# A change to a kernel

A Trainium2 kernel in raw Bass. Each change is traced through the code before it is run; then its result is given, and at the end why.

## The inputs

From the reference program:

~~~python
D_MODEL = 1024
BATCH = 1
SEQ = 256
DEPTH = 2
GRID_W = 64
CTX_LEN = 256
N_EVEN = (DEPTH + 1) // 2
N_ODD = DEPTH // 2
N_MOD = 6
NORM_EPS = 1e-6
ROPE_BASE = 10000.0
Q_BLOCK = 128
NEG_INF = -1e30
A_GROUPS = 4
A_GROUP_DIM = 128
A_WIDTH = A_GROUPS * A_GROUP_DIM
CHUNK = 128
B_HEADS = 4
B_HEAD_DIM = 64
B_WIDTH = B_HEADS * 2 * B_HEAD_DIM
EVEN_IN = 2 * A_WIDTH + 3 * B_WIDTH
C_HEADS = 8
C_HEAD_DIM = 64
C_WIDTH = C_HEADS * C_HEAD_DIM
WIN_H = 8
WIN_W = 16
D_HEADS = 4
D_NOPE = 64
D_ROPE = 32
D_VDIM = 128
Q_LORA = 256
KV_LORA = 128
D_WIDTH = D_HEADS * D_VDIM
ODD_IN = 3 * C_WIDTH + Q_LORA + KV_LORA + D_ROPE
MIX_WIDTH = A_WIDTH + B_WIDTH
D_FF = 2816
N_EXPERTS = 8
TOP_K = 2
D_FF_EXPERT = 3584
kernel_name = 'hybrid_diffusion_trunk'
~~~

The reference program's inputs, by name, type and shape:

~~~text
x: float32 [1, 256, 1024]
c: float32 [1, 1024]
ctx: float32 [1, 256, 1024]
c_ctx: float32 [1024]
w_mod: float32 [2, 1024, 6144]
b_mod: float32 [2, 6144]
norm_g: float32 [2, 4, 1024]
ev_w_in: float32 [1, 1024, 2560]
ev_w_out: float32 [1, 1024, 1024]
sgu_w: float32 [1, 4, 128, 128]
sgu_b: float32 [1, 4, 128]
sgu_g: float32 [1, 512]
diff_lq1: float32 [1, 64]
diff_lk1: float32 [1, 64]
diff_lq2: float32 [1, 64]
diff_lk2: float32 [1, 64]
diff_subln_g: float32 [1, 128]
ffn_w1: float32 [1, 1024, 2816]
ffn_w3: float32 [1, 1024, 2816]
ffn_w2: float32 [1, 2816, 1024]
od_w_in: float32 [1, 1024, 1952]
od_w_out: float32 [1, 1024, 1024]
na_rpb: float32 [1, 8, 15, 31]
mla_gq: float32 [1, 256]
mla_w_uq: float32 [1, 256, 384]
mla_gkv: float32 [1, 128]
mla_w_ukv: float32 [1, 128, 768]
router_w: float32 [1, 1024, 8]
moe_w1: float32 [1, 8, 1024, 3584]
moe_w3: float32 [1, 8, 1024, 3584]
moe_w2: float32 [1, 8, 3584, 1024]
~~~

## The kernel

This version passes the check below. Parts that the changes do not touch are left out, as marked.

~~~python
import math
import numpy as np
import concourse.bass as bass
from concourse import mybir
from contextlib import ExitStack
F32 = mybir.dt.float32
F32R = mybir.dt.float32r
I32 = mybir.dt.int32
U32 = mybir.dt.uint32
ALU = mybir.AluOpType
ACT = mybir.ActivationFunctionType
AX = mybir.AxisListType.X
P = 128
D = 1024
KT = D // P
CTX = 256
TOK = 512
# ... lines 18 to 27 left out
OD_IN = 1952
FF = 2816
FT = FF // P
NE = 8
FFE = 3584
JE = FFE // 512
UNIT = 2048
NRAW = 6
NSPLIT = 2
NSP_E = 3
# ... lines 38 to 44 stand in the diff
    i = np.arange(P)
# ... lines 46 to 56 left out
    start = np.clip(q - WIN_W // 2, 0, GRID - WIN_W)
# ... lines 58 to 63 stand in the diff
        inv = (1.0 / (np.float32(10000.0) ** (np.arange(n, dtype=np.float32) / np.float32(n)))).astype(np.float32)
# ... lines 65 to 72 left out
    return c, tab.reshape(P, 4 * SEQ)
# ... lines 74 to 106 stand in the diff
    for j in range(1, JE):
        order += [("a", j), ("b", j), ("d", j - 1)]
    return order + [("d", JE - 1)]
ORDER = expert_order()
NU = 2 * len(ORDER)
def trunk(nc, w, out):
    ctx = ExitStack()
    with ctx:
        def sb(name, shape, dt=F32):
            return ctx.enter_context(nc.sbuf_tensor(name, shape, dt))
        sems = {}
        def S(name):
            if name not in sems:
                sems[name] = ctx.enter_context(nc.semaphore(name))
            return sems[name]
        RAW = sb("raw_weights", [P, NRAW, UNIT])
        SPH = sb("split_high", [P, NSPLIT, UNIT], F32R)
        SPL = sb("split_low", [P, NSPLIT, UNIT], F32R)
        X = sb("residual", [P, KT, TOK])
        HH = sb("h_high", [P, KT, TOK], F32R)
        HL = sb("h_low", [P, KT, TOK], F32R)
        Y = sb("y", [P, KT, TOK])
        CON = sb("constants", [P, C_ALL])
        TAB = sb("angles", [P, 4, SEQ])
        IDR = sb("ident_r", [P, P], F32R)
# ... lines 132 to 137 stand in the diff
        OVS = ExitStack()
# ... lines 139 to 145 left out
        PS = [ctx.enter_context(nc.psum_tensor(f"bank{i}", [P, 512], F32)) for i in range(8)]
        ident, ones = CON[:, C_ID:C_ID + P], CON[:, C_ONE:C_ONE + P]
# ... lines 148 to 157 left out
        PB = Y[:, 0:4, :]
# ... lines 159 to 163 left out
        G = ov(0, FT * 512, FT, 512)
# ... lines 165 to 171 left out
        UNITS = weight_units(w)
# ... lines 173 to 182 stand in the diff
            elif kind == "latent":
                latent_at = r
                release.append(("mla_full", 12))
            else:
# ... lines 187 to 194 stand in the diff
            g = u % NSP_E
            if g < NSPLIT:
                return SPH[:, g, :], SPL[:, g, :]
# ... lines 198 to 202 left out
        def norm(name, nt, src, width, dim, ready, scratch=(SQ, RS)):
# ... lines 204 to 208 left out
        N = {
            "n0": norm("n0", KT, xs(0), TOK, D, ("x_in", lambda t: t + 1)),
            "n1": norm("n1", KT, ys(0), TOK, D, ("y_evac0", lambda t: t + 1)),
            "n2": norm("n2", KT, xs(0), TOK, D, ("n1_res", lambda t: t + 1)),
            "n3": norm("n3", KT, ys(0), TOK, D, ("ffn_evac", lambda t: KT)),
            "n4": norm("n4", KT, xs(0), TOK, D, ("n3_res", lambda t: t + 1)),
# ... lines 215 to 226 left out
        for i, name in enumerate(NORMS):
            N[name]["tiles_before"], N[name]["index"] = tiles, i
# ... lines 229 to 250 stand in the diff
            ins.then_inc(S("vector_step"), 1)
            dve.wait_ge(S("vector_step"), own_steps[0])
        def dve_rstd(dve, n):
            dve.wait_ge(*norm_root(n["name"]))
# ... lines 255 to 258 left out
        def dve_modulate(dve, n, c0, full=False):
            nt, wd = n["nt"], n["width"]
# ... lines 261 to 263 left out
                dve.tensor_tensor(TMP[:, t % 2, :wd], n["src"](t), RS[:, :wd], ALU.mult)\
# ... lines 265 to 274 left out
        def act_modulate(act, n, l, which, c0, full=False):
            a, sh = mod_vectors(l, which)
            nt, wd = n["nt"], n["width"]
# ... lines 278 to 289 left out
        def dve_residual(dve, n, l, which, c0):
            gg = VEC[:, l, 2 * which + 1]
            nt, wd = n["nt"], n["width"]
            def tmp(t):
                dve.tensor_tensor(TMP[:, t % 2, :wd], n["src"](t), RS[:, :wd], ALU.mult)\
# ... lines 295 to 307 left out
        def act_split(act, s):
            r = split_at[s]
            act.wait_ge(S(f"raw{r % NRAW}"), need[r])
            if s >= NSPLIT:
                act.wait_ge(*unit_used(s - NSPLIT))
            act.activation(SPH[:, s % NSPLIT, :], raw_of(r), ACT.Copy).then_inc(S("split_high_done"), 1)
        def dve_split(dve, s):
# ... lines 315 to 330 stand in the diff
            for j in range(2):
                if free[j] is not None:
                    pe.wait_ge(*free[j])
                parts = 1 if kind == "f" else 2
                for q in range(parts):
                    for k in range(KT):
                        if hready is not None and j == 0 and q == 0:
                            pe.wait_ge(S(hready), k + 1)
                        if kind == "f":
                            a = slice(256 * k + offs[j], 256 * k + offs[j] + P)
                            m = three(pe, banks[j][:, :TOK - c0], hi[:, a], lo[:, a], HH[:, k, c0:TOK],
                                      HL[:, k, c0:TOK], k == 0, k == KT - 1)
                        else:
                            tt = 2 * j + q
                            a, b = slice(P * tt, P * tt + P), slice(256 * k, 256 * k + 256)
                            m = three(pe, banks[j][:, 256 * q:256 * q + 256], HH[:, k, a], HL[:, k, a],
                                      hi[:, b], lo[:, b], k == 0, k == KT - 1)
# ... lines 348 to 371 stand in the diff
            return dve.scalar_tensor_tensor(VEC[:, l, which], MOD[:, l, m:m + 8, :], plus_one, g, ALU.add, ALU.mult)
        att0 = []
# ... lines 374 to 396 left out
        def pe_attention(pe, a, units, between=None):
            for i in range(len(units) + 2):
                if i < len(units):
                    u = units[i]
                    if i >= 2:
                        pe.wait_ge(S(f"exp{a}"), i - 1)
                    for m in range(len(u["q"])):
                        last = pe.matmul(PS[2 * (i % 2) + m][:, :P * u["nk"]], u["q"][m], u["k"][m],
                                         start=True, stop=True)
                    last.then_inc(S(f"scores{a}"), 1)
                if between is not None:
                    between(i)
                if 1 <= i <= len(units):
                    u = units[i - 1]
                    pe.wait_ge(S(f"prob{a}"), i)
                    if i >= 2:
                        pe.wait_ge(S(f"pt{a}"), i - 1)
                    for kt in range(u["nk"]):
                        last = pe.transpose(PS[4][:, P * kt:P * kt + P], PB[:, 2 * ((i - 1) % 2), P * kt:P * kt + P],
                                            ident)
                    last.then_inc(S(f"ptrans{a}"), 1)
                if i >= 2:
                    u = units[i - 2]
                    pe.wait_ge(S(f"pt{a}"), i - 1)
                    if i >= 3:
                        pe.wait_ge(S(f"o_evac{a}"), i - 2)
                    for kt in range(u["nk"]):
                        last = pe.matmul(PS[5][u["o"], :P], u["v"][kt], PT[:, i % 2, P * kt:P * kt + P],
                                         start=(kt == 0), stop=(kt == u["nk"] - 1))
                    last.then_inc(S(f"o{a}"), 1)
        def act_attention(act, a, units):
            for i in range(len(units) + 2):
                if i < len(units):
# ... lines 430 to 434 left out
                    for m in range(len(u["q"])):
                        src = PB[:, 2 * (i % 2), :n] if u["bias"] else PS[2 * (i % 2) + m][:, :n]
# ... lines 437 to 519 left out
        def dve_rope(dve, l):
            for i, (x, r, c, s) in enumerate(ropes(l)):
# ... lines 522 to 529 left out
                dve.tensor_tensor(x, t1, t2, ALU.add).then_inc(S(f"roped{l}"), 1)
        block = ctx.enter_context(nc.Block())
        @block.sync
        def _(sp):
            sp.dma_start(CON[:, :], w["consts"]).then_inc(S("consts_in"), 16)
# ... lines 535 to 544 left out
            sp.dma_start(OV[V_SUB:V_SUB + 1, P:2 * P], w["diff_subln_g"]).then_inc(S("rows_in"), 16)
# ... lines 546 to 552 stand in the diff
                        dst = dst.rearrange("p (k n) -> p k n", k=shape[0])
                    sp.dma_start(dst, src).then_inc(S(f"raw{r % NRAW}"), 16)
            def expert_load(b, e, u):
                kind, j = ORDER[u // 2]
                i = u % 2
                if kind == "d":
                    src = w["moe_w2"][0][e].rearrange("(k p) n -> p k n", p=P)[:, 4 * j + 2 * i:4 * j + 2 * i + 2, :]
                    dst = RAW[:, u % NRAW, :].rearrange("p (k n) -> p k n", k=2)
                else:
                    m = w["moe_w1" if kind == "a" else "moe_w3"][0][e].rearrange("(k p) n -> p k n", p=P)
                    src = m[:, 4 * i:4 * i + 4, 512 * j:512 * j + 512]
                    dst = RAW[:, u % NRAW, :].rearrange("p (k n) -> p k n", k=4)
                sp.dma_start(dst, src).then_inc(S(f"eraw{u % NRAW}"), 16)
            def experts(b):
                g0 = b * NE * NU
                for u in range(NRAW):
                    if b == 0:
                        sem, v = release[len(UNITS) - NRAW + (u - len(UNITS)) % NRAW]
# ... lines 571 to 583 left out
            for r in range(len(UNITS)):
                if r >= NRAW:
                    sem, v = release[r - NRAW]
# ... lines 587 to 598 left out
        def _(pool):
            pool.dma_start(Y[:, 0:4, :].rearrange("p (t f) n -> p t (f n)", t=2),
                           w["ctx"][0].rearrange("(t p) d -> p t d", p=P)).then_inc(S("tokens_in"), 16)
            pool.dma_start(Y[:, 4:8, :].rearrange("p (t f) n -> p t (f n)", t=2),
                           w["x"][0].rearrange("(t p) d -> p t d", p=P)).then_inc(S("tokens_in"), 16)
            for i, k in enumerate(("diff_lq1", "diff_lk1", "diff_lq2", "diff_lk2")):
# ... lines 605 to 612 stand in the diff
                if i >= 2:
# ... lines 614 to 626 left out
                pool.tensor_tensor(b, b, neg, ALU.add).then_inc(S("bias_ready"), 1)
        @block.scalar
        def _(act):
            act.wait_ge(S("consts_in"), 16)
            act.activation(IDR[:, :], ident, ACT.Copy).then_inc(S("ident_r"), 1)
# ... lines 632 to 650 stand in the diff
                    elif s < 4:
# ... lines 652 to 654 left out
                    elif s < 8:
                        act.activation(QK[:, 2 * (s - 4) + j, :], b[:, :], ACT.Copy).then_inc(S("ev_evac"), 1)
# ... lines 657 to 664 left out
            for g in range(4):
# ... lines 666 to 672 stand in the diff
                    act.wait_ge(S("squares_used"), N[f"sub{h - 2}"]["tiles_before"] + 1)
                act_squares(act, n)
                act_root(act, n)
# ... lines 676 to 715 stand in the diff
            act_squares(act, N["n3"])
            act_root(act, N["n3"])
# ... lines 718 to 728 stand in the diff
                    elif s < 4:
                        act.activation(KC[:, 2 * (s - 2) + j, :], b[:, :], ACT.Copy).then_inc(S("od_evac"), 1)
# ... lines 731 to 734 left out
                    elif s == 6:
                        act.activation(CQ[:, j, :], b[:, :SEQ], ACT.Copy).then_inc(S("od_evac"), 1)
                    elif j == 0:
                        act.activation(CKV, b[:, :], ACT.Copy).then_inc(S("od_evac"), 1)
# ... lines 739 to 745 left out
            for i in range(12):
                act.wait_ge(S("mla_full"), i + 1)
                b = PS[i % 2]
                if i < 4:
                    act.activation(QD[0:96, i, :], b[0:96, :SEQ], ACT.Copy).then_inc(S("mla_evac"), 1)
                elif i < 8:
# ... lines 752 to 765 stand in the diff
            act_squares(act, N["n6"])
            act_root(act, N["n6"])
            act_modulate(act, N["n6"], 1, 1, 256, full=True)
            for i in range(4):
                act.wait_ge(S("htok_full"), i + 1)
                t, f = i // 2, i % 2
                act.activation(HTH[:, t, 512 * f:512 * f + 512], PS[i][:, :], ACT.Copy).then_inc(S("htok_high"), 1)
            act.wait_ge(S("top_diff"), 1)
            act.activation(RT[:, 64:66], RT[:, 66:68], ACT.Exp).then_inc(S("top_exp"), 1)
            def experts(b):
                g0 = b * NE * NU
                for i in range(4):
                    act.wait_ge(S("pt_full"), 4 * b + i + 1)
                    act.activation(MPT[:, 2 * i:2 * i + 2, :], PS[i][:, :].rearrange("p (e n) -> p e n", e=2),
                                   ACT.Copy).then_inc(S("mpt_done"), 1)
# ... lines 781 to 789 left out
                with act.Fori(0, NE) as e:
                    for i, (kind, j) in enumerate(ORDER):
# ... lines 792 to 798 left out
                        kind, j = ORDER[i - 1]
# ... lines 800 to 810 left out
                    for c in range(2):
                        act.wait_ge(S("yg"), e * 2 + (2 * NE * b + c + 1))
                        act.activation(YEH[:, 512 * c:512 * c + 512],
                                       YG[:, 2 * c:2 * c + 2, :].rearrange("p a n -> p a n") if False else
                                       YG[:, 2 * c:2 * c + 2, :], ACT.Copy).then_inc(S("ye_high"), 1)
# ... lines 816 to 821 left out
            for i in range(4):
                act.wait_ge(S("out_full"), i + 1)
                act.activation(OUTT[:, i // 2, 512 * (i % 2):512 * (i % 2) + 512], PS[i][:, :], ACT.Copy)\
# ... lines 825 to 830 stand in the diff
            dve.tensor_copy(BM[:, :], PS[0][:, 0:96]).then_inc(S("cols_done"), 1)
# ... lines 832 to 845 left out
            for f in range(KT):
                dve.wait_ge(S("x_full"), f + 1)
# ... lines 848 to 862 stand in the diff
                        last = dve.bn_stats(Y[:, 5, 8 * t:8 * t + 6], SV[:, t, :])
# ... lines 864 to 869 left out
                if s == 5:
                    dve.wait_ge(S("sgu_std"), 1)
                    link(dve, dve.reciprocal(SM[:, 40:44], SM[:, 36:40]))
                    for t in range(TT):
# ... lines 874 to 888 stand in the diff
                if g >= 2:
                    dve.wait_ge(S("sgu_out"), g - 1)
                bias = SBB[:, P * g:P * g + P].rearrange("p (o n) -> p o n", o=1).to_broadcast([P, TT, P])
# ... lines 892 to 897 left out
                dve.wait_ge(S("sgu_high"), g + 1)
# ... lines 899 to 905 stand in the diff
                dve.scalar_tensor_tensor(OUN[:, h, :], OUN[:, h, :], SM[:, 24:25], n["rs"], ALU.mult, ALU.mult)\
                   .then_inc(S("sub_out"), 1)
            for h in range(4):
# ... lines 909 to 948 stand in the diff
            dve_rstd(dve, N["n3"])
            dve.wait_ge(S("ffn_evac"), 8)
            dve_residual(dve, N["n3"], 0, 1, 0)
# ... lines 952 to 959 stand in the diff
                for t in range(tiles):
# ... lines 961 to 970 stand in the diff
# ... lines 971 to 982 left out
            dve.wait_ge(S("direct_used"), len(direct_at))
# ... lines 984 to 1023 left out
            def experts(b):
# ... lines 1025 to 1048 left out
                with dve.Fori(0, NE) as e:
                    for i, (kind, j) in enumerate(ORDER):
# ... lines 1051 to 1057 left out
                        kind, j = ORDER[i - 1]
# ... lines 1059 to 1096 left out
        def _(pe):
            pe.wait_ge(S("consts_in"), 16)
            pe.wait_ge(S("rows_in"), 8 * 16)
            pe.transpose(PS[0][:, 0:96], OV[0:96, 0:P], CON[0:96, C_ID:C_ID + 96]).then_inc(S("cols_full"), 1)
# ... lines 1101 to 1104 left out
            for f in range(KT):
                if f >= 2:
                    pe.wait_ge(S("x_in"), f - 1)
                for t in range(TT):
                    c = f * P
                    src = Y[:, 2 * t:2 * t + 2, :].rearrange("p f n -> p (f n)")[:, c:c + P]
                    last = pe.transpose(PS[f % 2][:, P * t:P * t + P], src, ident)
                last.then_inc(S("x_full"), 1)
            pe.wait_ge(S("raw0"), need[0])
# ... lines 1114 to 1131 stand in the diff
            pe.wait_ge(S("ev_evac"), 20)
            for g in range(4):
# ... lines 1134 to 1137 left out
                                     start=True, stop=True)
# ... lines 1139 to 1170 stand in the diff
                    k = 2 * d + r
                    pe.wait_ge(S("gk_low"), k + 1)
                    for m in range(8):
                        a = slice(D * r + P * m, D * r + P * m + P)
                        last = three(pe, PS[m][:, :], hi[:, a], lo[:, a], HH[:, k % 4, :], HL[:, k % 4, :],
                                     k == 0, k == FT - 1)
                    last.then_inc(S("gk_used"), 1)
            pe.wait_ge(S("ffn_evac"), 8)
# ... lines 1179 to 1192 stand in the diff
            for i in range(12):
                if i == 0:
                    pe.wait_ge(S("latent"), 1)
                if i == 4:
                    pe.wait_ge(S("latent"), 2)
# ... lines 1198 to 1213 left out
# ... lines 1214 to 1224 stand in the diff
            r = direct_at[-1]
            pe.wait_ge(S(f"raw{r % NRAW}"), need[r])
            rw = raw_of(r)[:, 0:64].rearrange("p (k n) -> p k n", k=KT)
            pe.wait_ge(S("n6_h"), KT)
# ... lines 1229 to 1232 left out
            last.then_inc(S("direct_used"), 1)
# ... lines 1234 to 1250 left out
            def experts(b):
# ... lines 1252 to 1283 left out
                def up(e, i, xkind, j):
# ... lines 1285 to 1297 left out
                def turn(e, j):
# ... lines 1299 to 1302 left out
                    for k in range(4):
                        src = g[:, k // 2, P * (k % 2):P * (k % 2) + P]
                        last = pe.transpose(PS[6][:, P * k:P * k + P], src, ident)
                    last.then_inc(S("gt_full"), 1)
                def down(e, i, j):
# ... lines 1308 to 1361 left out
            for i in range(4):
                pe.wait_ge(S("n7_res"), 4 * (i % 2) + 4)
                for k in range(4):
                    src = X[:, 4 * (i % 2) + k, CTX + P * (i // 2):CTX + P * (i // 2) + P]
# ... lines 1366 to 1386 left out
~~~

## The check

Each version is built for the chip and then run in the instruction-level simulator with its race detector on. The run must end, and the outputs must be finite and agree with the reference within bounds. A version can fail by a data race, a semaphore race, a deadlock, NaN or inf, wrong values, a read of memory that it has not written, or a refusal by the build. The simulator fills memory that was never written with NaN and refuses most reads of bytes that still belong to an earlier tile. The race detector takes semaphore waits and drains, with what follows from them, as order. Queue order serves between TensorE's matmuls and transposes, except in the row-tile case below; on another engine it does not order a compute instruction's write after an earlier compute instruction's read, whatever the distance. It also counts as data races, when nothing orders them, two engines on one PSUM bank and 32-partition quadrant, reads included; two matmuls from different row tiles of one tiling mode into one bank and quadrant; and two Pool instructions in which different Q7 cores both read or both write the same 16 partitions, the cores being counted from each operand's start partition. A wait on an engine's compute instruction covers its earlier compute instructions. Most reads of SBUF or PSUM bytes last written under another tensor's name are refused, padding included.

## Change 1, to the kernel above

~~~diff
--- before.py
+++ after.py
@@ -38,7 +38,8 @@
 CAP = 128
 LAM_INIT = 0.8 - 0.6 * math.exp(-0.3 * 0)
 C_ID, C_ONE, C_R0, C_R1, C_TRI, C_IOTA, C_MASK, C_NEG = 0, 128, 256, 384, 480, 608, 736, 800
-C_ALL = 864
+C_SEL = 864
+C_ALL = 896
 V_NG, V_C, V_GQ, V_GKV, V_SUB, V_SG, V_ALL = 0, 64, 80, 82, 83, 84, 88
 def constants():
     c = np.zeros((P, C_ALL), np.float32)
@@ -58,6 +59,8 @@
     inside = (k[None, :] >= start[:, None]) & (k[None, :] < start[:, None] + WIN_W)
     c[:, C_MASK:C_MASK + GRID] = inside
     c[:, C_NEG:C_NEG + GRID] = np.where(inside, 0.0, -1e30)
+    for r in range(64):
+        c[r, C_SEL + 2 * (r % 16) + (r // 16) % 2] = 1.0
     t = np.arange(SEQ)
     def angles(dim):
         n = dim // 4
@@ -74,33 +77,28 @@
 def weight_units(w):
     def cols(m, c0, n=256):
         return [(0, (KT, n), m.rearrange("(k p) n -> p k n", p=P)[:, :, c0:c0 + n])]
-    def mod(l, m):
-        return "direct", cols(w["w_mod"][l], 256 * m)
-    units = [("direct", [(0, (4, P), w["sgu_w"][0].rearrange("g p q -> p g q"))])]
-    units += [mod(0, m) for m in range(8)]
+    def mods(l, m0, m1):
+        return [("split", f"mod{l}", cols(w["w_mod"][l], 256 * m)) for m in range(m0, m1)]
+    units = [("direct", "sgu", [(0, (4, P), w["sgu_w"][0].rearrange("g p q -> p g q"))])]
+    units += mods(0, 0, 8)
     for s in range(10):
-        units.append(("split", cols(w["ev_w_in"][0], 256 * s)))
-        if s < 8:
-            units += [mod(0, 8 + 2 * s), mod(0, 9 + 2 * s)]
-    units += [mod(1, m) for m in range(24)]
-    units += [("split", cols(w["ev_w_out"][0], 256 * s)) for s in range(4)]
+        units.append(("split", "ev", cols(w["ev_w_in"][0], 256 * s)))
+        units += mods(0, 8 + 2 * s, min(10 + 2 * s, 24))
+    units += [("split", "evo", cols(w["ev_w_out"][0], 256 * s)) for s in range(4)]
     for s in range(FT // 2):
-        units += [("split", cols(w["ffn_w1"][0], 256 * s)), ("split", cols(w["ffn_w3"][0], 256 * s))]
+        units += [("split", "up", cols(w["ffn_w1"][0], 256 * s)), ("split", "up", cols(w["ffn_w3"][0], 256 * s))]
+        units += mods(1, s, min(s + 1, 8))
     down = w["ffn_w2"][0].rearrange("(k p) n -> p k n", p=P)
-    units += [("split", [(0, (2, D), down[:, 2 * s:2 * s + 2, :])]) for s in range(FT // 2)]
+    units += [("split", "down", [(0, (2, D), down[:, 2 * s:2 * s + 2, :])]) for s in range(FT // 2)]
     od = w["od_w_in"][0]
-    units += [("split", cols(od, 256 * s)) for s in range(7)]
-    units.append(("split", cols(od, OD_IN - 256)))
-    units.append(("latent", [(0, (2, 384), w["mla_w_uq"][0].rearrange("(k p) n -> p k n", p=P)),
-                             (768, (768,), w["mla_w_ukv"][0])]))
-    units += [("split", cols(w["od_w_out"][0], 256 * s)) for s in range(4)]
-    units.append(("direct", [(0, (KT, NE), w["router_w"][0].rearrange("(k p) n -> p k n", p=P))]))
+    for s in range(8):
+        units.append(("split", "od", cols(od, min(256 * s, OD_IN - 256))))
+        units += mods(1, 8 + 2 * s, 10 + 2 * s)
+    units.append(("latent", "latent", [(0, (2, 384), w["mla_w_uq"][0].rearrange("(k p) n -> p k n", p=P)),
+                                       (768, (768,), w["mla_w_ukv"][0])]))
+    units += [("split", "odo", cols(w["od_w_out"][0], 256 * s)) for s in range(4)]
+    units.append(("direct", "router", [(0, (KT, NE), w["router_w"][0].rearrange("(k p) n -> p k n", p=P))]))
     return units
-S_EV, S_EVO = 0, 10
-S_UP, S_DOWN = S_EVO + 4, S_EVO + 4 + FT
-S_OD = S_DOWN + FT // 2
-S_ODO = S_OD + 8
-S_END = S_ODO + 4
 NORMS = ["n0", "sub0", "sub1", "sub2", "sub3", "n1", "n2", "n3", "n4", "cq", "ckv", "n5", "n6", "n7"]
 def expert_order():
     order = [("a", 0), ("b", 0)]
@@ -132,6 +130,9 @@
         BM = sb("b_mod_cols", [P, 96])
         VC = sb("vector_cols", [P, V_ALL])
         SC = sb("silu_c", [P, KT, 2])
+        SCR = sb("silu_c_halves", [P, 4 * KT + P], F32R)
+        MROW = sb("mod_row_buffers", [36, 512])
+        MT = sb("mod_tiles", [64, 2, P])
         MOD = sb("modulation", [P, 2, 48, 2])
         VEC = sb("affine", [P, 2, 4, KT, 2])
         SM = sb("small", [P, 64])
@@ -173,10 +174,15 @@
         need, count = [], [0] * NRAW
         release, ns, nd = [], 0, 0
         split_at, direct_at = [], []
-        for r, (kind, parts) in enumerate(UNITS):
+        of = {}
+        full_after = []
+        for r, (kind, stage, parts) in enumerate(UNITS):
             count[r % NRAW] += 16 * len(parts)
             need.append(count[r % NRAW])
             if kind == "split":
+                of.setdefault(stage, []).append(ns)
+                full_after.append((full_after[-1] if ns else 0)
+                                  + (0 if stage == "down" else 1 if stage[:3] == "mod" else 2))
                 ns += 1
                 split_at.append(r)
                 release.append(("split_low_done", ns))
@@ -187,8 +193,16 @@
                 nd += 1
                 direct_at.append(r)
                 release.append(("direct_used", nd))
-        assert ns == S_END
-        raw_base = list(count)
+        stage_of = [UNITS[r][1] for r in split_at]
+        def run(stage):
+            s, last, out_, i = of[stage][0], of[stage][-1], [], 0
+            while s <= last or (s < ns and stage_of[s][:3] == "mod"):
+                mod = stage_of[s][:3] == "mod"
+                out_.append((s, None if mod else i))
+                i += not mod
+                s += 1
+            return out_
+        mod_index = {s: i for i, s in enumerate(of["mod0"] + of["mod1"])}
         def raw_of(r):
             return RAW[:, r % NRAW, :]
         def esplit(u):
@@ -229,22 +243,25 @@
             tiles += N[name]["nt"]
         def norm_root(name):
             return S("norm_root"), N[name]["index"] + 1
+        def act_square(act, n, t):
+            act.wait_ge(S(n["ready"][0]), n["ready"][1](t))
+            if t >= 2:
+                act.wait_ge(S("squares_used"), n["tiles_before"] + t - 1)
+            act.activation(n["sq"][:, t % 2, :n["width"]], n["src"](t), ACT.Square).then_inc(S("squares"), 1)
         def act_squares(act, n):
             for t in range(n["nt"]):
-                act.wait_ge(S(n["ready"][0]), n["ready"][1](t))
-                if t >= 2:
-                    act.wait_ge(S("squares_used"), n["tiles_before"] + t - 1)
-                act.activation(n["sq"][:, t % 2, :n["width"]], n["src"](t), ACT.Square)\
-                   .then_inc(S("squares"), 1)
+                act_square(act, n, t)
         def act_root(act, n):
             act.wait_ge(S("squares_used"), n["tiles_before"] + n["nt"])
             act.activation(n["rs"][:, :n["width"]], PS[6][:, :n["width"]], ACT.Sqrt,
                            bias=SM[:, 0:1], scale=1.0 / n["dim"]).then_inc(S("norm_root"), 1)
+        def pe_sum(pe, n, t):
+            pe.wait_ge(S("squares"), n["tiles_before"] + t + 1)
+            pe.matmul(PS[6][:, :n["width"]], ones, n["sq"][:, t % 2, :n["width"]],
+                      start=(t == 0), stop=(t == n["nt"] - 1)).then_inc(S("squares_used"), 1)
         def pe_sums(pe, n):
             for t in range(n["nt"]):
-                pe.wait_ge(S("squares"), n["tiles_before"] + t + 1)
-                pe.matmul(PS[6][:, :n["width"]], ones, n["sq"][:, t % 2, :n["width"]],
-                          start=(t == 0), stop=(t == n["nt"] - 1)).then_inc(S("squares_used"), 1)
+                pe_sum(pe, n, t)
         own_steps = [0]
         def link(dve, ins):
             own_steps[0] += 1
@@ -315,16 +332,23 @@
             dve.wait_ge(S("split_high_done"), s + 1)
             dve.tensor_tensor(SPL[:, s % NSPLIT, :], raw_of(split_at[s]), SPH[:, s % NSPLIT, :].bitcast(F32),
                               ALU.subtract).then_inc(S("split_low_done"), 1)
+        def upto(eng, one):
+            at = [0]
+            def to(s):
+                while at[0] <= min(s, ns - 1):
+                    one(eng, at[0])
+                    at[0] += 1
+            return to
         def three(pe, ps, wh, wl, xh, xl, first, last):
             pe.matmul(ps, wh, xh, start=first, stop=False)
             pe.matmul(ps, wh, xl, start=False, stop=False)
             return pe.matmul(ps, wl, xh, start=False, stop=last)
         def bank_full(s, j):
-            return S("bank_full"), 2 * (s if s < S_DOWN else s - FT // 2) + j + 1
+            return S("bank_full"), full_after[s] - 1 + j
         def unit_used(s):
-            if S_DOWN <= s < S_OD:
-                return S("gk_used"), 2 * (s - S_DOWN) + 2
-            return bank_full(s, 1)
+            if s in of["down"]:
+                return S("gk_used"), 2 * of["down"].index(s) + 2
+            return S("bank_full"), full_after[s]
         def gemm_unit(pe, s, kind, c0, banks, free, hready=None, offs=(0, 128)):
             hi, lo = SPH[:, s % NSPLIT, :], SPL[:, s % NSPLIT, :]
             pe.wait_ge(S("split_low_done"), s + 1)
@@ -348,24 +372,46 @@
                 if j == 0:
                     m.then_inc(S("bank_full"), 1)
             m.then_inc(S("bank_full"), 1)
-        def mod_unit(pe, d, l, m):
-            r = direct_at[d]
-            pe.wait_ge(S(f"raw{r % NRAW}"), need[r])
-            for j in range(2):
-                c = 96 * l + 4 * m + 2 * j
-                for k in range(KT):
-                    a = 256 * k + 128 * j
-                    last = pe.matmul(PS[7][:, c:c + 2], raw_of(r)[:, a:a + P], SC[:, k, :],
-                                     start=(k == 0), stop=(k == KT - 1))
-            last.then_inc(S("direct_used"), 1)
-        def dve_mod(dve, step, l, m0, m1):
-            n = m1 - m0
-            dve.tensor_tensor(MOD[:, l, m0:m1, :],
-                              PS[7][:, 96 * l + 2 * m0:96 * l + 2 * m1].rearrange("p (m v) -> p m v", v=2),
-                              BM[:, 48 * l + m0:48 * l + m1].rearrange("p (m o) -> p m o", o=1)
-                              .to_broadcast([P, n, 2]),
-                              ALU.add).then_inc(S("mod_evac"), 1)
-            dve.wait_ge(S("mod_evac"), step)
+        def pe_mod(pe, s):
+            i = mod_index[s]
+            if i % 2 == 0 and i >= 2:
+                pe.wait_ge(S("mod_rows"), i // 2)
+            pe.wait_ge(S("split_low_done"), s + 1)
+            o = PS[7][:, 256 * (i % 2):256 * (i % 2) + 256]
+            for k in range(KT):
+                for half in (SPH, SPL):
+                    last = pe.matmul(o, SCR[:, 4 * k:4 * k + P], half[:, s % NSPLIT, 256 * k:256 * k + 256],
+                                     start=(k == 0 and half is SPH), stop=(k == KT - 1 and half is SPL))
+            last.then_inc(S("bank_full"), 1)
+        def act_mod(act, s):
+            i = mod_index[s]
+            if i % 2 == 0:
+                return
+            n = i // 2
+            act.wait_ge(*unit_used(s))
+            if n >= 2:
+                act.wait_ge(S(f"mod_moved{n % 2}"), 64 * (n // 2))
+            act.activation(MROW[32 * (n % 2):32 * (n % 2) + 4, :], PS[7][0:4, :], ACT.Copy).then_inc(S("mod_rows"), 1)
+        def pool_mod(pool, n):
+            pool.wait_ge(S("mod_rows"), n + 1)
+            if n >= 8 and n % 4 == 0:
+                pool.wait_ge(S("mod_full"), n // 4 - 1)
+            for r in range(4):
+                pool.dma_start(MT[16 * r + 4 * (n % 4):16 * r + 4 * (n % 4) + 4, (n // 4) % 2, :],
+                               MROW[32 * (n % 2) + r:32 * (n % 2) + r + 1, :].rearrange("r (m c) -> r m c", m=4))\
+                    .then_inc(S(f"mod_moved{n % 2}"), 16)
+        def pe_mod_third(pe, t):
+            for b in range(2):
+                pe.wait_ge(S(f"mod_moved{b}"), 64 * 2 * (t + 1))
+            pe.matmul(PS[6][:, 0:32], MT[0:64, t % 2, :], CON[0:64, C_SEL:C_SEL + 32],
+                      start=True, stop=True).then_inc(S("mod_full"), 1)
+        def dve_mod_third(dve, t):
+            l, m0 = t // 3, 16 * (t % 3)
+            dve.wait_ge(S("mod_full"), t + 1)
+            dve.tensor_tensor(MOD[:, l, m0:m0 + 16, :], PS[6][:, 0:32].rearrange("p (m v) -> p m v", v=2),
+                              BM[:, 48 * l + m0:48 * l + m0 + 16].rearrange("p (m o) -> p m o", o=1)
+                              .to_broadcast([P, 16, 2]), ALU.add).then_inc(S("mod_evac"), 1)
+            dve.wait_ge(S("mod_evac"), t + 1)
         def dve_affine(dve, l, which, plus_one, m):
             g = VC[:, V_NG + 8 * (4 * l + which):V_NG + 8 * (4 * l + which) + 8]\
                 .rearrange("p (m o) -> p m o", o=1).to_broadcast([P, KT, 2])
@@ -546,7 +592,7 @@
             sp.dma_start(OV[V_SG:V_SG + 4, P:2 * P], w["sgu_g"][0].rearrange("(m p) -> m p", p=P))\
               .then_inc(S("rows_in"), 16)
             def load(r):
-                for off, shape, src in UNITS[r][1]:
+                for off, shape, src in UNITS[r][2]:
                     n = int(np.prod(shape))
                     dst = raw_of(r)[:, off:off + n]
                     if len(shape) == 2:
@@ -605,8 +651,12 @@
                 pool.dma_start(OV[:, 256 + 64 * i:320 + 64 * i], bass.AP(w[k].tensor, 0, [[0, P], [1, 64]]))\
                     .then_inc(S("lambda_in"), 16)
             pool.dma_start(TAB[:, :, :].rearrange("p a b -> p (a b)"), w["angles"]).then_inc(S("angles_in"), 16)
+            for n in range(4):
+                pool_mod(pool, n)
             pool.wait_ge(S("x_in"), KT)
             pool.dma_start(SBB, bass.AP(w["sgu_b"].tensor, 0, [[0, P], [1, 512]])).then_inc(S("sgu_b_in"), 16)
+            for n in range(4, 24):
+                pool_mod(pool, n)
             pool.wait_ge(S("n4_hl"), KT)
             for i in range(NB_):
                 h, qb = att1[i]["bias"]
@@ -632,19 +682,29 @@
             act.wait_ge(S("cols_done"), 2)
             act.activation(SC[:, :, 0], VC[:, V_C:V_C + 8], ACT.Silu)
             act.activation(SC[:, :, 1], VC[:, V_C + 8:V_C + 16], ACT.Silu).then_inc(S("silu_c"), 1)
+            act.wait_ge(S("silu_c"), 1)
+            act.wait_ge(S("halves_clear"), 1)
+            act.activation(SCR[:, 0:4 * KT].rearrange("p (k c) -> p k c", c=4)[:, :, 0:2], SC[:, :, :], ACT.Copy)\
+               .then_inc(S("silu_high"), 1)
+            to = upto(act, act_split)
+            to(0)
             act.wait_ge(S("lam_dots"), 1)
             act.activation(SM[:, 4:6], SM[:, 2:4], ACT.Exp).then_inc(S("lam_exp"), 1)
-            act_split(act, S_EV)
             act.wait_ge(S("eps"), 1)
-            act_squares(act, N["n0"])
+            for s in range(8):
+                to(s + 1)
+                act_mod(act, s)
+                act_square(act, N["n0"], s)
             act_root(act, N["n0"])
             act.wait_ge(S("affine"), 1)
             act_modulate(act, N["n0"], 0, 0, 0)
-            for s in range(10):
-                if s + 1 < 10:
-                    act_split(act, S_EV + s + 1)
+            for g, s in run("ev"):
+                to(g + 1)
+                if s is None:
+                    act_mod(act, g)
+                    continue
                 for j in range(2):
-                    act.wait_ge(*bank_full(S_EV + s, j))
+                    act.wait_ge(*bank_full(g, j))
                     b = PS[j]
                     if s < 2:
                         act.activation(U[:, 2 * s + j, :], b[:, :], ACT.Gelu_apprx_tanh).then_inc(S("ev_evac"), 1)
@@ -666,7 +726,6 @@
                 act.wait_ge(S("sgu_out"), g + 1)
                 act.activation(HH[:, g, :], U[:, g, :], ACT.Copy).then_inc(S("sgu_high"), 1)
             act_attention(act, 0, att0)
-            act_split(act, S_EVO)
             for h in range(4):
                 n = N[f"sub{h}"]
                 if h >= 2:
@@ -676,40 +735,38 @@
             for h in range(4):
                 act.wait_ge(S("sub_out"), h + 1)
                 act.activation(HH[:, 4 + h, :], OUN[:, h, :], ACT.Copy).then_inc(S("sub_high"), 1)
-            for s in range(4):
-                if s + 1 < 4:
-                    act_split(act, S_EVO + s + 1)
+            for g, s in run("evo"):
+                to(g + 1)
                 for j in range(2):
-                    act.wait_ge(*bank_full(S_EVO + s, j))
+                    act.wait_ge(*bank_full(g, j))
                     act.activation(Y[:, 2 * s + j, :], PS[j][:, :], ACT.Copy).then_inc(S("y_evac0"), 1)
-            act_split(act, S_UP)
             act_squares(act, N["n1"])
             act_root(act, N["n1"])
             act_squares(act, N["n2"])
             act_root(act, N["n2"])
             act_modulate(act, N["n2"], 0, 1, 0)
-            for s in range(FT):
-                if s + 1 < FT:
-                    act_split(act, S_UP + s + 1)
+            for g, s in run("up"):
+                to(g + 1)
+                if s is None:
+                    act_mod(act, g)
+                    continue
                 if s % 2 == 0:
                     p = s // 2
                     for j in range(2):
-                        act.wait_ge(*bank_full(S_UP + s, j))
+                        act.wait_ge(*bank_full(g, j))
                         if p >= 2:
                             act.wait_ge(S("g_done"), 2 * (p - 2) + j + 1)
-                        act.activation(Y[:, 2 * (p % 2) + j, :], PS[4 * (p % 2) + j][:, :], ACT.Silu)\
+                        act.activation(Y[:, 2 * (p % 2) + j, :], PS[(4 * p + j) % 6][:, :], ACT.Silu)\
                            .then_inc(S("silu_done"), 1)
-            act_split(act, S_DOWN)
             for k in range(FT):
                 act.wait_ge(S("g_done"), k + 1)
                 if k == 0:
-                    act.wait_ge(*unit_used(S_DOWN - 1))
+                    act.wait_ge(*unit_used(of["up"][-1]))
                 if k >= 4:
                     act.wait_ge(S("gk_used"), k - 3)
                 act.activation(HH[:, k % 4, :], G[:, k, :], ACT.Copy).then_inc(S("gk_high"), 1)
-                if k % 2 == 1 and k // 2 + 1 < FT // 2:
-                    act_split(act, S_DOWN + k // 2 + 1)
-            act_split(act, S_OD)
+                if k % 2 == 1:
+                    to(of["down"][k // 2] + 1)
             act.wait_ge(S("gk_used"), FT)
             for m in range(4):
                 act.activation(Y[:, m, :], PS[m][:, :], ACT.Copy).then_inc(S("ffn_evac"), 1)
@@ -718,11 +775,13 @@
             act_squares(act, N["n4"])
             act_root(act, N["n4"])
             act_modulate(act, N["n4"], 1, 0, 0)
-            for s in range(8):
-                if s + 1 < 8:
-                    act_split(act, S_OD + s + 1)
+            for g, s in run("od"):
+                to(g + 1)
+                if s is None:
+                    act_mod(act, g)
+                    continue
                 for j in range(2):
-                    act.wait_ge(*bank_full(S_OD + s, j))
+                    act.wait_ge(*bank_full(g, j))
                     b = PS[j]
                     if s < 2:
                         act.activation(QC[:, 2 * s + j, :], b[:, :SEQ], ACT.Copy).then_inc(S("od_evac"), 1)
@@ -752,14 +811,12 @@
                     act.activation(KD[0:64, i - 4, :], b[0:64, :], ACT.Copy).then_inc(S("mla_evac"), 1)
                 else:
                     act.activation(VD[:, i - 8, :], b[:, :], ACT.Copy).then_inc(S("mla_evac"), 1)
-            act.wait_ge(*unit_used(S_ODO - 1))
+            act.wait_ge(*unit_used(of["odo"][0] - 1))
             act_attention(act, 1, att1)
-            act_split(act, S_ODO)
-            for s in range(4):
-                if s + 1 < 4:
-                    act_split(act, S_ODO + s + 1)
+            for g, s in run("odo"):
+                to(g + 1)
                 for j in range(2):
-                    act.wait_ge(*bank_full(S_ODO + s, j))
+                    act.wait_ge(*bank_full(g, j))
                     act.activation(Y[:, 2 * s + j, 256:512], PS[j][:, :SEQ], ACT.Copy).then_inc(S("y_evac1"), 1)
             act_squares(act, N["n5"])
             act_root(act, N["n5"])
@@ -825,6 +882,7 @@
                    .then_inc(S("out_ready"), 1)
         @block.vector
         def _(dve):
+            dve.memset(SCR[:, :].bitcast(F32), 0.0).then_inc(S("halves_clear"), 1)
             link(dve, dve.memset(SM[:, :], 0.0))
             dve.memset(SM[:, 0:1], EPS).then_inc(S("eps"), 1)
             dve.wait_ge(S("cols_full"), 2)
@@ -848,15 +906,20 @@
                 dve.tensor_copy(X[:, f, :], PS[f % 2][:, :]).then_inc(S("x_in"), 1)
             dve.wait_ge(S("direct_used"), 1)
             dve.tensor_copy(WST, PS[2][:, :]).then_inc(S("wst"), 1)
-            dve_split(dve, S_EV)
-            dve.wait_ge(S("direct_used"), 9)
-            dve_mod(dve, 1, 0, 0, 16)
+            dve.wait_ge(S("silu_high"), 1)
+            scr = SCR[:, 0:4 * KT].rearrange("p (k c) -> p k c", c=4)
+            dve.tensor_tensor(scr[:, :, 2:4], SC[:, :, :], scr[:, :, 0:2].bitcast(F32), ALU.subtract)\
+               .then_inc(S("silu_low"), 1)
+            to = upto(dve, dve_split)
+            to(8)
+            dve_mod_third(dve, 0)
             dve_affine(dve, 0, 0, 1.0, 8).then_inc(S("affine"), 1)
             dve_rstd(dve, N["n0"])
             dve_modulate(dve, N["n0"], 0)
-            for s in range(10):
-                if s + 1 < 10:
-                    dve_split(dve, S_EV + s + 1)
+            for g, s in run("ev"):
+                to(g + 1)
+                if s == 6:
+                    dve_mod_third(dve, 1)
                 if s == 4:
                     dve.wait_ge(S("ev_evac"), 8)
                     for t in range(TT):
@@ -874,15 +937,14 @@
                         last = dve.tensor_scalar(SV[:, t, :], SV[:, t, :], Y[:, 5, 64 + 2 * t:65 + 2 * t],
                                                  SM[:, 40 + t:41 + t], ALU.subtract, ALU.mult)
                     last.then_inc(S("sgu_v"), 1)
-            dve.wait_ge(S("direct_used"), 25)
-            dve_mod(dve, 2, 0, 16, 48)
+            dve_mod_third(dve, 2)
             dve_affine(dve, 0, 1, 0.0, 16)
             dve_affine(dve, 0, 2, 1.0, 32)
             dve_affine(dve, 0, 3, 0.0, 40).then_inc(S("affine"), 1)
             dve.wait_ge(S("angles_in"), 16)
             dve_rope(dve, 0)
             dve.wait_ge(S("sgu_b_in"), 16)
-            dve.wait_ge(*unit_used(S_EV + 9))
+            dve.wait_ge(*unit_used(of["ev"][-1]))
             for g in range(4):
                 t1 = Y[:, 4 + g % 2, :]
                 dve.wait_ge(S("sgu_full"), g + 1)
@@ -899,7 +961,6 @@
                 dve.tensor_tensor(HL[:, g, :], U[:, g, :], HH[:, g, :].bitcast(F32), ALU.subtract)\
                    .then_inc(S("mix0"), 1)
             dve_attention(dve, 0, att0)
-            dve_split(dve, S_EVO)
             for h in range(4):
                 n = N[f"sub{h}"]
                 dve_rstd(dve, n)
@@ -909,40 +970,31 @@
                 dve.wait_ge(S("sub_high"), h + 1)
                 dve.tensor_tensor(HL[:, 4 + h, :], OUN[:, h, :], HH[:, 4 + h, :].bitcast(F32), ALU.subtract)\
                    .then_inc(S("mix0"), 1)
-            dve.wait_ge(S("direct_used"), 49)
-            dve_mod(dve, 3, 1, 0, 48)
-            dve_affine(dve, 1, 0, 1.0, 8)
-            dve_affine(dve, 1, 1, 0.0, 16)
-            dve_affine(dve, 1, 2, 1.0, 32)
-            dve_affine(dve, 1, 3, 0.0, 40).then_inc(S("affine"), 1)
-            dve.wait_ge(S("affine"), 3)
-            for s in range(3):
-                dve_split(dve, S_EVO + s + 1)
-            dve_split(dve, S_UP)
+            to(of["evo"][-1] + 1)
             dve_rstd(dve, N["n1"])
             dve_residual(dve, N["n1"], 0, 0, 0)
             dve.wait_ge(S("n1_res"), KT)
             dve_rstd(dve, N["n2"])
             dve_modulate(dve, N["n2"], 0)
-            for s in range(FT):
-                if s + 1 < FT:
-                    dve_split(dve, S_UP + s + 1)
-                if s % 2 == 1:
+            for g, s in run("up"):
+                to(g + 1)
+                if s is not None and s % 2 == 1:
                     p = s // 2
                     for j in range(2):
-                        dve.wait_ge(*bank_full(S_UP + s, j))
+                        dve.wait_ge(*bank_full(g, j))
                         dve.wait_ge(S("silu_done"), 2 * p + j + 1)
-                        dve.tensor_tensor(G[:, 2 * p + j, :], PS[4 * (p % 2) + 2 + j][:, :],
+                        dve.tensor_tensor(G[:, 2 * p + j, :], PS[(4 * p + 2 + j) % 6][:, :],
                                           Y[:, 2 * (p % 2) + j, :], ALU.mult).then_inc(S("g_done"), 1)
-            dve_split(dve, S_DOWN)
+                if s == 19:
+                    dve_mod_third(dve, 3)
+                    dve_affine(dve, 1, 0, 1.0, 8).then_inc(S("affine"), 1)
             dve.wait_ge(S("g_done"), FT)
             for k in range(FT):
                 dve.wait_ge(S("gk_high"), k + 1)
                 dve.tensor_tensor(HL[:, k % 4, :], G[:, k, :], HH[:, k % 4, :].bitcast(F32), ALU.subtract)\
                    .then_inc(S("gk_low"), 1)
-                if k % 2 == 1 and k // 2 + 1 < FT // 2:
-                    dve_split(dve, S_DOWN + k // 2 + 1)
-            dve_split(dve, S_OD)
+                if k % 2 == 1:
+                    to(of["down"][k // 2] + 1)
             dve.wait_ge(S("gk_used"), FT)
             for m in range(4, 8):
                 dve.tensor_copy(Y[:, m, :], PS[m][:, :]).then_inc(S("ffn_evac"), 1)
@@ -952,8 +1004,10 @@
             dve.wait_ge(S("n3_res"), KT)
             dve_rstd(dve, N["n4"])
             dve_modulate(dve, N["n4"], 0)
-            for s in range(7):
-                dve_split(dve, S_OD + s + 1)
+            for g, s in run("od"):
+                to(g + 1)
+                if s == 6:
+                    dve_mod_third(dve, 4)
             for name, gain, tiles in (("cq", V_GQ, 2), ("ckv", V_GKV, 1)):
                 n = N[name]
                 dve_rstd(dve, n)
@@ -961,10 +1015,14 @@
                     last = dve.scalar_tensor_tensor(n["src"](t), n["src"](t), VC[:, gain + t:gain + t + 1],
                                                     n["rs"][:, :n["width"]], ALU.mult, ALU.mult)
                 last.then_inc(S("latent"), 1)
+            dve_mod_third(dve, 5)
+            dve_affine(dve, 1, 1, 0.0, 16)
+            dve_affine(dve, 1, 2, 1.0, 32)
+            dve_affine(dve, 1, 3, 0.0, 40).then_inc(S("affine"), 1)
+            dve.wait_ge(S("affine"), 4)
             dve_rope(dve, 1)
             dve_attention(dve, 1, att1)
-            for s in range(4):
-                dve_split(dve, S_ODO + s)
+            to(ns - 1)
             dve_rstd(dve, N["n5"])
             dve_residual(dve, N["n5"], 1, 0, 256)
             dve.wait_ge(S("n5_res"), KT)
@@ -1114,18 +1172,21 @@
             for g in range(4):
                 last = pe.transpose(PS[2][:, P * g:P * g + P], raw_of(0)[:, P * g:P * g + P], ident)
             last.then_inc(S("direct_used"), 1)
-            pe.wait_ge(S("silu_c"), 1)
-            for m in range(8):
-                mod_unit(pe, 1 + m, 0, m)
-            pe_sums(pe, N["n0"])
-            pe.wait_ge(S("mod_evac"), 1)
-            for s in range(10):
+            pe.wait_ge(S("silu_low"), 1)
+            for s in range(8):
+                pe_mod(pe, s)
+                pe_sum(pe, N["n0"], s)
+            pe.wait_ge(*norm_root("n0"))
+            pe_mod_third(pe, 0)
+            for g, s in run("ev"):
+                if s is None:
+                    pe_mod(pe, g)
+                    continue
+                if s in (6, 9):
+                    pe_mod_third(pe, 1 if s == 6 else 2)
                 kind = "t" if s in (2, 3, 8, 9) else "f"
                 free = [(S("ev_evac"), 2 * s - 1 + j) if s else None for j in range(2)]
-                gemm_unit(pe, S_EV + s, kind, 0, PS, free, "n0_hl" if s == 0 else None)
-                if s < 8:
-                    mod_unit(pe, 9 + 2 * s, 0, 8 + 2 * s)
-                    mod_unit(pe, 10 + 2 * s, 0, 9 + 2 * s)
+                gemm_unit(pe, g, kind, 0, PS, free, "n0_hl" if s == 0 else None)
             pe_rope(pe, 0, lambda i: (S("ev_evac"), 9 + i))
             pe.wait_ge(S("sgu_v"), 1)
             pe.wait_ge(S("wst"), 1)
@@ -1139,32 +1200,34 @@
                 last.then_inc(S("sgu_full"), 1)
             pe.wait_ge(S("roped0"), 8)
             pe.wait_ge(S("sgu_mixed"), 4)
-            pe.wait_ge(S("mod_evac"), 2)
-            def layer1_modulation(i):
-                for m in range(2 * i, min(2 * i + 2, 24)):
-                    mod_unit(pe, 25 + m, 1, m)
-            pe_attention(pe, 0, att0, layer1_modulation)
+            pe.wait_ge(S("mod_evac"), 3)
+            pe_attention(pe, 0, att0)
             for h in range(4):
                 if h >= 1:
                     pe.wait_ge(*norm_root(f"sub{h - 1}"))
                 pe_sums(pe, N[f"sub{h}"])
-            for s in range(4):
+            for g, s in run("evo"):
                 free = [(S("y_evac0"), 2 * s - 1 + j) if s else None for j in range(2)]
-                gemm_unit(pe, S_EVO + s, "f", 0, PS, free, "mix0" if s == 0 else None)
+                gemm_unit(pe, g, "f", 0, PS, free, "mix0" if s == 0 else None)
             pe_sums(pe, N["n1"])
             pe.wait_ge(*norm_root("n1"))
             pe_sums(pe, N["n2"])
-            pe.wait_ge(S("mod_evac"), 3)
-            for s in range(FT):
-                p, v = s // 2, s % 2
+            for g, s in run("up"):
+                if s is None:
+                    pe_mod(pe, g)
+                    continue
+                if s == 18:
+                    pe_mod_third(pe, 3)
                 free = [None, None]
-                if p >= 2:
-                    free = [(S("g_done"), 2 * (p - 2) + j + 1) for j in range(2)]
-                gemm_unit(pe, S_UP + s, "f", 0, PS[4 * (p % 2) + 2 * v:4 * (p % 2) + 2 * v + 2], free,
-                          "n2_hl" if s == 0 else None)
+                for j in range(2):
+                    f = 2 * s + j - 6
+                    if f >= 0:
+                        free[j] = (S("g_done" if f // 2 % 2 else "silu_done"), 2 * (f // 4) + f % 2 + 1)
+                gemm_unit(pe, g, "f", 0, [PS[(2 * s + j) % 6] for j in range(2)], free, "n2_hl" if s == 0 else None)
+            pe.wait_ge(S("mod_evac"), 4)
             pe.wait_ge(S("g_done"), FT)
             for d in range(FT // 2):
-                s = S_DOWN + d
+                s = of["down"][d]
                 hi, lo = SPH[:, s % NSPLIT, :], SPL[:, s % NSPLIT, :]
                 pe.wait_ge(S("split_low_done"), s + 1)
                 for r in range(2):
@@ -1179,14 +1242,22 @@
             pe_sums(pe, N["n3"])
             pe.wait_ge(*norm_root("n3"))
             pe_sums(pe, N["n4"])
-            for s in range(8):
+            for g, s in run("od"):
+                if s is None:
+                    pe_mod(pe, g)
+                    continue
+                if s == 6:
+                    pe_mod_third(pe, 4)
                 kind, c0 = ("t", 0) if s in (4, 5) else ("f", 256 if s in (0, 1, 6) else 0)
                 free = [(S("od_evac"), 2 * s - 1 + j) if s else None for j in range(2)]
-                gemm_unit(pe, S_OD + s, kind, c0, PS, free, "n4_hl" if s == 0 else None,
+                gemm_unit(pe, g, kind, c0, PS, free, "n4_hl" if s == 0 else None,
                           offs=(96, 128) if s == 7 else (0, 128))
+            pe.wait_ge(S("mod_evac"), 5)
             pe_sums(pe, N["cq"])
             pe.wait_ge(*norm_root("cq"))
             pe_sums(pe, N["ckv"])
+            pe.wait_ge(*norm_root("ckv"))
+            pe_mod_third(pe, 5)
             r = latent_at
             pe.wait_ge(S(f"raw{r % NRAW}"), need[r])
             uq, ukv = raw_of(r)[:, 0:768].rearrange("p (k n) -> p k n", k=2), raw_of(r)[:, 768:1536]
@@ -1214,11 +1285,12 @@
             pe_rope(pe, 1, lambda i: (S("mla_evac"), 12))
             pe.wait_ge(S("roped1"), 8)
             pe_attention(pe, 1, att1)
-            for s in range(4):
+            for g, s in run("odo"):
                 free = [(S("y_evac1"), 2 * s - 1 + j) if s else None for j in range(2)]
                 if s == 0:
                     pe.wait_ge(S("o_evac1"), len(att1))
-                gemm_unit(pe, S_ODO + s, "f", 256, PS, free)
+                gemm_unit(pe, g, "f", 256, PS, free)
+            pe.wait_ge(S("mod_evac"), 6)
             pe_sums(pe, N["n5"])
             pe.wait_ge(*norm_root("n5"))
             pe_sums(pe, N["n6"])
~~~

### Trace

**Step 1, the hunks.**
- Constants: `C_SEL = 864`, `C_ALL` becomes 896, and a 64-row selector is filled.
- `weight_units`: modulation units become kind "split" with a stage name. Layer 1's units move into the up and od stages, and the `S_*` constants go.
- Tiles: `SCR` [128,160] F32R, `MROW` [36,512] and `MT` [64,2,128] are added.
- Bookkeeping: `of`, `full_after`, `run`, `mod_index`. `raw_base` goes.
- Helpers: `act_square`, `pe_sum` and `upto` are added; `bank_full` and `unit_used` are re-derived.
- Modulation helpers: `pe_mod` (PS[7]), `act_mod` (MROW), `pool_mod` (DMA to MT), `pe_mod_third` (PS[6]), `dve_mod_third` (MOD).
- Pool, ACT, DVE and PE streams are rewritten around these. Up banks become modulo 6, and `affine` now reaches 4.

**Step 2, arithmetic of the new product.** `SCR[:, 4*k:4*k+P]` starts at 0 and, for k=7, ends at 156 of 160. Output rows 0 to 3 are high(v0), high(v1), low(v0), low(v1); the other rows are junk, and `PS[7][0:4, :]` drops them. SPH and SPL both accumulate. The odd unit's `start=True` clears bits over the whole bank, which the Trainium skill's PSUM page says leaves the data alone, and the even half is already complete. Does the transposing matmul map correctly? Row 16r+4(n%4)+m of MT holds row r, tile 4(n%4)+m. The selector puts row r at column 2*(r%16)+(r//16)%2, so rows 0 and 32 both add into v=0 of tile 0. Values agree.

**Step 3, who fills SCR.** The DVE memset increments `halves_clear`. ACT waits for it and writes columns 0:2, then increments `silu_high`. DVE waits, writes 2:4 and increments `silu_low`, for which PE waits. The tail 32..159 has the memset bytes, under the same tensor name. The memset goes through `.bitcast(F32)` while the matmul reads F32R; zero is exact either way. Whether the builder demands a rounding producer is not stated in the Trainium skill, so some build risk remains.

**Step 4, opening loop.** ACT at s=0: `to(1)`, no copy, square 0. PE: mod 0, sum 0. At s=1, ACT splits unit 2 after `unit_used(0)` = `bank_full` 1, then waits for `bank_full` 2 and copies n=0. PE at s=2 waits for `mod_rows` 1, already due. At s=7 ACT splits unit 8 after unit 6, waits for 8 and copies n=3. DVE `to(8)` supplies the low halves 0..8. PE then waits for n0's root, which ACT issues after its loop. `pe_mod_third(0)` needs 128 on each `mod_moved`, made by n=0..3, which Pool issues before its `x_in` wait. No cycle arises.

**Step 5, can `mod_moved` be met by the wrong DMAs?** Even n use semaphore 0. Before copy n=2 ACT waits for 64, all four DMAs of n=0. Before n=4 it waits for 128, so n=4's increments cannot fill PE's wait for 128. Middle: t=3 asks for 512, eight batches of 64 per parity, n≤15. Last: t=5 asks for 768, twelve batches. Each wait is the full total, as the DMA page asks. MROW reuse has the same wait. For MT, n=8 waits for `mod_full` 1 and n=20 for 4, which cover the slot's previous reader.

**Step 6, DMA operands.** The source is one partition viewed as [1,4,128]; the destination is [4,128] on four partitions stepped by dim 0. Element counts match, 512. The rule on partitions in later dimensions is respected, since the source never steps a partition there. Unequal rank is left to the builder, another small build risk.

**Step 7, stage lists and counts.** In ev, unit 8 is s=0, then mods 8 and 9; s=8 and s=9 have none after them. Thirds 1 and 2 at s=6 and s=9 need mod indices up to 15 and 23, issued after s=3 and s=7. Up has mods after pairs 0..7, so third 3 at s=18 is supplied. Od's third 4 at s=6 needs mods through s=3. The trailing two mods are caught by `run`'s second condition, before third 5. `full_after` adds 1 per mod, 2 per gemm and 0 for down, exactly the `bank_full` increments PE makes.

**Step 8, PS[6] handovers.** Third 1 follows `n0_hl`, which DVE signals after third 0's evacuation. Is third 2 ordered after DVE's read for third 1? PE's s=8 gemm waits for that unit's `split_low_done`, issued by DVE in the item just before, later than its s=6 item. That closes it. Sub norms wait for `mod_evac` 3, down for 4, cq for 5, n5 for 6. `pe_rope`'s banks are left out; nothing is concluded about them.

**Step 9, PS[7].** Each even unit waits for the previous `mod_rows`. Down writes banks 0..7: `mod_evac` 4 implies the n=15 move, hence ACT's last read. After down, `ffn_evac` 8 precedes the next mod.

**Step 10, up banks.** s=3, j=0: bank 0, f=0, wait `silu_done` 1. s=4: bank 2, f=2, `g_done` 1. s=5: bank 4, f=4, `silu_done` 3. s=21, j=1: bank 1, f=37, f//2=18, `silu_done` 20, the p=9 tile at (36+1)%6=1. Readers and writers agree, and banks 6 and 7 stay clear.

**Step 11, split run-ahead.** Down k=1: `to` asks for down1, whose slot waits for the last up unit. k=3: down2 waits for `gk_used` 2, already reachable. k=21: od0 waits for `gk_used` 20. ACT and DVE advance alike. The last six units are still latent, four odo and router, so expert loading finds the same releases; `direct_used` ends at 2 = `len(direct_at)`.

**Step 12, moved `affine` wait.** DVE formerly waited for 3 before n1's residual. Now attention's waits, downstream of `roped0`, cover the layer-0 vectors. Vector (1,0) is covered by `g_done` FT and the rest by the wait for 4. ACT sees (1,0) through `n3_res`. Pool reaches `n4_hl` after batch 23, before attention 1 needs its bias, without a loop.

**Step 13, space and names.** Growth per partition is 640+2048+1024+128 = 3840 bytes. Printed tiles with G's 45056 come to 206752 against about 208 KiB; further allocations are left out, so the total cannot be formed. Uses of `S_*` or `raw_base` in unseen lines cannot be judged.

**Step 14, weighing.** No fault appears in the printed lines. The riskiest new access is third 2's write of PS[6] over DVE's read, closed by the s=8 gemm's `split_low_done` wait. The residual risks are build refusals: space, F32R production and DMA rank. The forecast is a pass.

Verdict before the run: it passes the check (chance of passing: 76 in 100).

### Result

The version passed the check.

## Why change 1 passed

A near version failed with a semaphore race:

~~~text
SemaphoreRace: Activation (I-1435) waits for semaphore $126 mod_moved >= 64, which can be met by Pool (I-1148) (incremented it to 16), Pool (I-1149) (incremented it to 32), Pool (I-1150) (incremented it to 48), Pool (I-1151) (incremented it to 64) and also by Pool (I-1153) (incremented it to 80), Pool (I-1154) (incremented it to 96), Pool (I-1155) (incremented it to 112), Pool (I-1156) (incremented it to 128): on hardware the wait may pass after either.
~~~

From that version to this one:

~~~diff
--- before.py
+++ after.py
@@ -391,5 +391,5 @@
             act.wait_ge(*unit_used(s))
             if n >= 2:
-                act.wait_ge(S("mod_moved"), 64 * (n - 1))
+                act.wait_ge(S(f"mod_moved{n % 2}"), 64 * (n // 2))
             act.activation(MROW[32 * (n % 2):32 * (n % 2) + 4, :], PS[7][0:4, :], ACT.Copy).then_inc(S("mod_rows"), 1)
         def pool_mod(pool, n):
@@ -399,7 +399,9 @@
             for r in range(4):
                 pool.dma_start(MT[16 * r + 4 * (n % 4):16 * r + 4 * (n % 4) + 4, (n // 4) % 2, :],
-                               MROW[32 * (n % 2) + r:32 * (n % 2) + r + 1, :].rearrange("r (m c) -> r m c", m=4)).then_inc(S("mod_moved"), 16)
+                               MROW[32 * (n % 2) + r:32 * (n % 2) + r + 1, :].rearrange("r (m c) -> r m c", m=4))\
+                    .then_inc(S(f"mod_moved{n % 2}"), 16)
         def pe_mod_third(pe, t):
-            pe.wait_ge(S("mod_moved"), 64 * 4 * (t + 1))
+            for b in range(2):
+                pe.wait_ge(S(f"mod_moved{b}"), 64 * 2 * (t + 1))
             pe.matmul(PS[6][:, 0:32], MT[0:64, t % 2, :], CON[0:64, C_SEL:C_SEL + 32],
                       start=True, stop=True).then_inc(S("mod_full"), 1)
~~~

The delicate place is the reuse of `MROW`, two row buffers at partitions 0 and 32. Each is emptied by four Pool DMAs before ACT overwrites it.

In the near version all batches incremented one `mod_moved`. ACT waited for `64 * (n - 1)`, which is 64 before copy n=2. The message lists I-1148 to I-1151 raising it to 64 and I-1153 to I-1156 raising it to 128, likely batches n=0 and n=1. Nothing orders batch 1 after batch 0, so batch 1's completions could fill the 64 while batch 0 was still reading its buffer. The rule is in the message. The DMA page says the same of two DMAs in flight on one semaphore.

The passing code increments `S(f"mod_moved{n % 2}")` and waits for `64 * (n // 2)`. Copy n=2 needs 64 on semaphore 0, where only batch 0 has been issued, because batch 2 waits for `mod_rows` 3, which copy n=2 itself makes. The same argument holds at every n. PE asks both semaphores for `64 * 2 * (t + 1)`: 128 at t=0 and 768 at t=5. Batch 4 starts only after ACT has seen 128 on semaphore 0, so no later batch can meet PE's wait.

On a chip. No chip run of this version is shown, and a pass in the simulator leaves that open.

The trace in hindsight. Step 5 decided it: it asked whether other DMAs could meet `mod_moved` and closed that with the parity of n and full totals. Its 64, 128, 512 and 768 recount correctly.

One false detail is in step 9, "Each even unit waits for the previous `mod_rows`": the code has `i % 2 == 0 and i >= 2`, so index 0 does not wait, and there is no earlier copy for it to wait for.

The pass settles the doubts of steps 3, 6 and 13 for this build and simulator: the F32R memset, the DMA with unequal ranks, space, and names in left-out lines. Step 8 left the banks of `pe_rope` open because those lines are not printed; the check found no conflict there. Step 14 named the PS[6] handover as riskiest, while the near version broke on `mod_moved`.

To carry over. When a change moves rotating buffers by DMA, check for each wait that every increment it does not count is ordered after the wait or after the increments it counts; two unordered batches on one semaphore break this when a wait counts only one of them, and here one semaphore per buffer with full totals keeps it.
